# Moving the stores of the kept expert activations from the SP queue to the Activation queue

A Trainium2 kernel in raw Bass, reviewed for correctness before it was run.

## The reference

~~~python
import jax, jax.numpy as jnp
from jax import lax
import numpy as np
D_MODEL = 1024
BATCH = 1
SEQ = 512
DEPTH = 1
CHUNK = 64
MIX_WIDTH = D_MODEL
CONV_W = MIX_WIDTH // 2
LRU_W = MIX_WIDTH - CONV_W
N_CONV_HEADS = 8
N_LRU_HEADS = 8
CONV_HD = CONV_W // N_CONV_HEADS
LRU_HD = LRU_W // N_LRU_HEADS
SHORT_CONV_K = 3
LRU_CONV_K = 4
LRU_C = 8.0
N_IN = 3 * CONV_W + 2 * LRU_W
PEER_HEADS = 8
PEER_TOPK = 16
N_KEYS = 128
N_EXPERTS = N_KEYS * N_KEYS
PEER_DK = 128
PEER_DK_HALF = PEER_DK // 2
PEER_BLOCK = 128
EPS = 1e-6
def rmsnorm(x, g):
    x32 = x.astype(jnp.float32)
    y = x32 * lax.rsqrt(jnp.mean(x32 * x32, axis=-1, keepdims=True) + EPS)
    return y.astype(x.dtype) * g
def head_rmsnorm(y, g, n_heads):
    b, s, w = y.shape
    yh = y.reshape(b, s, n_heads, w // n_heads).astype(jnp.float32)
    yh = yh * lax.rsqrt(jnp.mean(yh * yh, axis=-1, keepdims=True) + EPS)
    return yh.reshape(b, s, w).astype(y.dtype) * g
def modulate(h, shift, scale):
    return h * (1.0 + scale[:, None, :]) + shift[:, None, :]
def causal_dwconv(x, w):
    k_w = w.shape[0]
    s = x.shape[1]
    xp = jnp.pad(x, ((0, 0), (k_w - 1, 0), (0, 0)))
    out = xp[:, 0:s] * w[0]
    for k in range(1, k_w):
        out = out + xp[:, k:k + s] * w[k]
    return out
def rg_lru(xr, w_r, b_r, w_i, b_i, lam):
    b, s, _ = xr.shape
    xh = xr.reshape(b, s, N_LRU_HEADS, LRU_HD)
    r = jax.nn.sigmoid(jnp.einsum('bshi,hij->bshj', xh, w_r) + b_r).astype(jnp.float32)
    i = jax.nn.sigmoid(jnp.einsum('bshi,hij->bshj', xh, w_i) + b_i).astype(jnp.float32)
    log_a = -LRU_C * r * jax.nn.softplus(-lam.astype(jnp.float32))
    a = jnp.exp(log_a)
    u = jnp.sqrt(-jnp.expm1(2.0 * log_a)) * (i * xh.astype(jnp.float32))
    def combine(e1, e2):
        a1, b1 = e1
        a2, b2 = e2
        return a1 * a2, a2 * b1 + b2
    _, h = lax.associative_scan(combine, (a, u), axis=1)
    return h.reshape(b, s, LRU_W).astype(xr.dtype)
def peer(h, w_q, sub_keys, expert_u, expert_v):
    b, s, d = h.shape
    t = b * s
    hb = h.reshape(t // PEER_BLOCK, PEER_BLOCK, d)
    kk = PEER_TOPK * PEER_TOPK
    def block(xb):
        p = xb.shape[0]
        q = (xb @ w_q).reshape(p, PEER_HEADS, 2, PEER_DK_HALF)
        sc = jnp.einsum('phcd,hcnd->phcn', q, sub_keys).astype(jnp.float32)
        top_s, top_i = lax.top_k(sc, PEER_TOPK)
        cand_s = (top_s[:, :, 0, :, None] + top_s[:, :, 1, None, :]).reshape(p, PEER_HEADS, kk)
        cand_i = (top_i[:, :, 0, :, None] * N_KEYS + top_i[:, :, 1, None, :]).reshape(p, PEER_HEADS, kk)
        best_s, best_pos = lax.top_k(cand_s, PEER_TOPK)
        idx = jnp.take_along_axis(cand_i, best_pos, axis=-1)
        g = jax.nn.softmax(best_s, axis=-1)
        u_sel = expert_u[idx]
        act = jax.nn.gelu(jnp.einsum('phkd,pd->phk', u_sel, xb), approximate=False)
        coef = (g * act.astype(jnp.float32)).astype(xb.dtype)
        return jnp.einsum('phk,phkd->pd', coef, expert_v[idx])
    return lax.map(block, hb).reshape(b, s, d)
def first_inputs(seed: int = 0) -> dict:
    key = jax.random.key(seed)
    ks = jax.random.split(key, 24)
    f32 = jnp.float32
    L = DEPTH
    def nrm(k, shape, scale):
        return jax.random.normal(k, shape, f32) * scale
    a8 = jax.random.uniform(ks[13], (L, N_LRU_HEADS, LRU_HD), f32, 0.9, 0.999)
    a_base = a8 ** (1.0 / LRU_C)
    lru_lambda = jnp.log(a_base) - jnp.log1p(-a_base)
    return {
        "x": nrm(ks[0], (BATCH, SEQ, D_MODEL), 1.0),
        "c": nrm(ks[1], (BATCH, D_MODEL), 1.0),
        "w_ada": nrm(ks[2], (L, D_MODEL, 6 * D_MODEL), 0.5 * D_MODEL ** -0.5),
        "b_ada": nrm(ks[3], (L, 6 * D_MODEL), 0.02),
        "norm1_g": 1.0 + nrm(ks[4], (L, D_MODEL), 0.02),
        "w_in": nrm(ks[5], (L, D_MODEL, N_IN), D_MODEL ** -0.5),
        "conv_a_w": nrm(ks[6], (L, SHORT_CONV_K, CONV_W), SHORT_CONV_K ** -0.5),
        "conv_b_w": nrm(ks[7], (L, LRU_CONV_K, LRU_W), LRU_CONV_K ** -0.5),
        "conv_b_b": nrm(ks[8], (L, LRU_W), 0.02),
        "w_r": nrm(ks[9], (L, N_LRU_HEADS, LRU_HD, LRU_HD), LRU_HD ** -0.5),
        "b_r": nrm(ks[10], (L, N_LRU_HEADS, LRU_HD), 0.02),
        "w_i": nrm(ks[11], (L, N_LRU_HEADS, LRU_HD, LRU_HD), LRU_HD ** -0.5),
        "b_i": nrm(ks[12], (L, N_LRU_HEADS, LRU_HD), 0.02),
        "lru_lambda": lru_lambda,
        "gn_a": 1.0 + nrm(ks[14], (L, CONV_W), 0.02),
        "gn_b": 1.0 + nrm(ks[15], (L, LRU_W), 0.02),
        "w_out": nrm(ks[16], (L, MIX_WIDTH, D_MODEL), MIX_WIDTH ** -0.5),
        "norm2_g": 1.0 + nrm(ks[17], (L, D_MODEL), 0.02),
        "w_q": nrm(ks[18], (L, D_MODEL, PEER_HEADS * PEER_DK), D_MODEL ** -0.5),
        "sub_keys": nrm(ks[19], (L, PEER_HEADS, 2, N_KEYS, PEER_DK_HALF), PEER_DK_HALF ** -0.5),
        "expert_u": nrm(ks[20], (L, N_EXPERTS, D_MODEL), D_MODEL ** -0.5),
        "expert_v": nrm(ks[21], (L, N_EXPERTS, D_MODEL), PEER_HEADS ** -0.5),
        "final_g": 1.0 + nrm(ks[22], (D_MODEL,), 0.02),
    }
def first_block(x, c, w_ada, b_ada, norm1_g, w_in, conv_a_w, conv_b_w, conv_b_b,
              w_r, b_r, w_i, b_i, lru_lambda, gn_a, gn_b, w_out,
              norm2_g, w_q, sub_keys, expert_u, expert_v, final_g):
    c_act = jax.nn.silu(c)
    for l in range(DEPTH):
        ada = c_act @ w_ada[l] + b_ada[l]
        sh1, sc1, g1, sh2, sc2, g2 = jnp.split(ada, 6, axis=-1)
        h = modulate(rmsnorm(x, norm1_g[l]), sh1, sc1)
        z = h @ w_in[l]
        gate_b, gate_c, xa, xr, gr = jnp.split(
            z, [CONV_W, 2 * CONV_W, 3 * CONV_W, 3 * CONV_W + LRU_W], axis=-1)
        y_a = gate_b * causal_dwconv(gate_c * xa, conv_a_w[l])
        xr = causal_dwconv(xr, conv_b_w[l]) + conv_b_b[l]
        y_b = rg_lru(xr, w_r[l], b_r[l], w_i[l], b_i[l], lru_lambda[l]) * jax.nn.gelu(gr)
        y = jnp.concatenate([head_rmsnorm(y_a, gn_a[l], N_CONV_HEADS),
                             head_rmsnorm(y_b, gn_b[l], N_LRU_HEADS)], axis=-1) @ w_out[l]
        x = x + g1[:, None, :] * y
        h = modulate(rmsnorm(x, norm2_g[l]), sh2, sc2)
        x = x + g2[:, None, :] * peer(h, w_q[l], sub_keys[l], expert_u[l], expert_v[l])
    return rmsnorm(x, final_g)
Q_BLOCK = 128
A_HEADS = 8
A_HEAD_DIM = 64
A_WIDTH = A_HEADS * A_HEAD_DIM
B_HEADS = 8
B_Q_RANK = 256
B_KV_RANK = 128
B_NOPE = 64
B_ROPE = 32
B_V_DIM = 64
B_WIDTH = B_HEADS * B_V_DIM
ROPE_BASE = 10000.0
FFN_HIDDEN = 2816
NORM_EPS = 1e-6
NEG_INF = -1e30
IN_SIZES = (A_WIDTH, A_WIDTH, A_WIDTH, A_HEADS, B_Q_RANK, B_KV_RANK, B_ROPE, D_MODEL, D_MODEL)
IN_WIDTH = 3 * A_WIDTH + A_HEADS + B_Q_RANK + B_KV_RANK + B_ROPE + 2 * D_MODEL
def rms_norm(x, g):
    xf = x.astype(jnp.float32)
    y = xf * lax.rsqrt(jnp.mean(xf * xf, axis=-1, keepdims=True) + NORM_EPS)
    return (y * g.astype(jnp.float32)).astype(x.dtype)
def rope_cos_sin(positions):
    half = B_ROPE // 2
    inv_freq = ROPE_BASE ** (-jnp.arange(half, dtype=jnp.float32) / half)
    ang = positions.astype(jnp.float32)[..., None] * inv_freq
    return jnp.cos(ang), jnp.sin(ang)
def apply_rope(x, cos, sin):
    xf = x.astype(jnp.float32)
    x1, x2 = jnp.split(xf, 2, axis=-1)
    out = jnp.concatenate([x1 * cos - x2 * sin, x2 * cos + x1 * sin], axis=-1)
    return out.astype(x.dtype)
def to_blocks(t):
    b, s = t.shape[0], t.shape[1]
    return t.reshape((b, s // Q_BLOCK, Q_BLOCK) + t.shape[2:]).swapaxes(0, 1)
def from_blocks(t):
    t = t.swapaxes(0, 1)
    return t.reshape((t.shape[0], t.shape[1] * t.shape[2]) + t.shape[3:])
def forgetting_attention(q, k, v, log_f):
    s_len = q.shape[1]
    nb = s_len // Q_BLOCK
    scale = A_HEAD_DIM ** -0.5
    c = jnp.cumsum(log_f, axis=1)
    c_keys = c.transpose(0, 2, 1)
    k_pos = jnp.arange(s_len)
    def one_block(args):
        i, q_i, c_i = args
        q_pos = i * Q_BLOCK + jnp.arange(Q_BLOCK)
        s = jnp.einsum('bqhd,bkhd->bhqk', q_i, k, preferred_element_type=jnp.float32) * scale
        bias = c_i.transpose(0, 2, 1)[..., :, None] - c_keys[..., None, :]
        mask = k_pos[None, :] <= q_pos[:, None]
        s = jnp.where(mask, s + bias, NEG_INF)
        p = jax.nn.softmax(s, axis=-1).astype(v.dtype)
        return jnp.einsum('bhqk,bkhd->bqhd', p, v)
    out = lax.map(one_block, (jnp.arange(nb), to_blocks(q), to_blocks(c)))
    return from_blocks(out)
def latent_attention(q_nope, q_rope, k_nope, k_rope, v):
    s_len = q_nope.shape[1]
    nb = s_len // Q_BLOCK
    scale = (B_NOPE + B_ROPE) ** -0.5
    k_chunk = jnp.arange(s_len) // CHUNK
    def one_block(args):
        i, qn, qr = args
        q_chunk = (i * Q_BLOCK + jnp.arange(Q_BLOCK)) // CHUNK
        s = (jnp.einsum('bqhd,bkhd->bhqk', qn, k_nope, preferred_element_type=jnp.float32)
             + jnp.einsum('bqhr,bkr->bhqk', qr, k_rope, preferred_element_type=jnp.float32))
        s = jnp.where(k_chunk[None, :] <= q_chunk[:, None], s * scale, NEG_INF)
        p = jax.nn.softmax(s, axis=-1).astype(v.dtype)
        return jnp.einsum('bhqk,bkhd->bqhd', p, v)
    out = lax.map(one_block, (jnp.arange(nb), to_blocks(q_nope), to_blocks(q_rope)))
    return from_blocks(out)
def hybrid_mixer(xn, cos, sin, w_in, b_forget, q_a_norm_g, w_q_up, kv_a_norm_g, w_kv_up,
                 w_branch_a, w_branch_b, b_gate, w_out):
    bsz, s_len, _ = xn.shape
    splits = [int(v) for v in np.cumsum(IN_SIZES)[:-1]]
    proj = xn @ w_in
    qa, ka, va, fa, cq, ckv, kr, ga, gb = jnp.split(proj, splits, axis=-1)
    qa = qa.reshape(bsz, s_len, A_HEADS, A_HEAD_DIM)
    ka = ka.reshape(bsz, s_len, A_HEADS, A_HEAD_DIM)
    va = va.reshape(bsz, s_len, A_HEADS, A_HEAD_DIM)
    log_f = jax.nn.log_sigmoid((fa + b_forget).astype(jnp.float32))
    ya = forgetting_attention(qa, ka, va, log_f).reshape(bsz, s_len, A_WIDTH)
    qb = (rms_norm(cq, q_a_norm_g) @ w_q_up).reshape(bsz, s_len, B_HEADS, B_NOPE + B_ROPE)
    q_nope, q_rope = qb[..., :B_NOPE], qb[..., B_NOPE:]
    q_rope = apply_rope(q_rope, cos[:, :, None, :], sin[:, :, None, :])
    kv = (rms_norm(ckv, kv_a_norm_g) @ w_kv_up).reshape(bsz, s_len, B_HEADS, B_NOPE + B_V_DIM)
    k_nope, vb = kv[..., :B_NOPE], kv[..., B_NOPE:]
    k_rope = apply_rope(kr, cos, sin)
    yb = latent_attention(q_nope, q_rope, k_nope, k_rope, vb).reshape(bsz, s_len, B_WIDTH)
    gate_a = jax.nn.sigmoid(ga + b_gate[:D_MODEL])
    gate_b = jax.nn.sigmoid(gb + b_gate[D_MODEL:])
    merged = gate_a * (ya @ w_branch_a) + gate_b * (yb @ w_branch_b)
    return merged @ w_out
def swiglu(xn, w_gate, w_up, w_down):
    return (jax.nn.silu(xn @ w_gate) * (xn @ w_up)) @ w_down
def second_inputs(seed: int = 0) -> dict:
    key = jax.random.key(seed)
    ks = jax.random.split(key, 20)
    f32 = jnp.float32
    def w(k, shape, fan_in):
        return jax.random.normal(k, shape, f32) * (fan_in ** -0.5)
    def gain(k, shape):
        return 1.0 + 0.05 * jax.random.normal(k, shape, f32)
    x = jax.random.normal(ks[0], (BATCH, SEQ, D_MODEL), f32)
    offsets = jax.random.randint(ks[1], (BATCH, 1), 0, 100000, dtype=jnp.int32)
    positions = offsets + jnp.arange(SEQ, dtype=jnp.int32)[None, :]
    return {
        "x": x,
        "positions": positions,
        "norm_mix_g": gain(ks[2], (DEPTH, D_MODEL)),
        "w_in": w(ks[3], (DEPTH, D_MODEL, IN_WIDTH), D_MODEL),
        "b_forget": jax.random.uniform(ks[4], (DEPTH, A_HEADS), f32, 1.0, 5.0),
        "q_a_norm_g": gain(ks[5], (DEPTH, B_Q_RANK)),
        "w_q_up": w(ks[6], (DEPTH, B_Q_RANK, B_HEADS * (B_NOPE + B_ROPE)), B_Q_RANK),
        "kv_a_norm_g": gain(ks[7], (DEPTH, B_KV_RANK)),
        "w_kv_up": w(ks[8], (DEPTH, B_KV_RANK, B_HEADS * (B_NOPE + B_V_DIM)), B_KV_RANK),
        "w_branch_a": w(ks[9], (DEPTH, A_WIDTH, D_MODEL), A_WIDTH),
        "w_branch_b": w(ks[10], (DEPTH, B_WIDTH, D_MODEL), B_WIDTH),
        "b_gate": 0.02 * jax.random.normal(ks[11], (DEPTH, 2 * D_MODEL), f32),
        "w_out": w(ks[12], (DEPTH, D_MODEL, D_MODEL), D_MODEL),
        "norm_ffn_g": gain(ks[13], (DEPTH, D_MODEL)),
        "w_ffn_gate": w(ks[14], (DEPTH, D_MODEL, FFN_HIDDEN), D_MODEL),
        "w_ffn_up": w(ks[15], (DEPTH, D_MODEL, FFN_HIDDEN), D_MODEL),
        "w_ffn_down": w(ks[16], (DEPTH, FFN_HIDDEN, D_MODEL), FFN_HIDDEN),
        "norm_final_g": gain(ks[17], (D_MODEL,)),
    }
def second_block(x, positions, norm_mix_g, w_in, b_forget, q_a_norm_g, w_q_up, kv_a_norm_g,
              w_kv_up, w_branch_a, w_branch_b, b_gate, w_out, norm_ffn_g, w_ffn_gate,
              w_ffn_up, w_ffn_down, norm_final_g):
    cos, sin = rope_cos_sin(positions)
    h = x
    for l in range(DEPTH):
        xn = rms_norm(h, norm_mix_g[l])
        h = h + hybrid_mixer(xn, cos, sin, w_in[l], b_forget[l], q_a_norm_g[l], w_q_up[l],
                             kv_a_norm_g[l], w_kv_up[l], w_branch_a[l], w_branch_b[l],
                             b_gate[l], w_out[l])
        hn = rms_norm(h, norm_ffn_g[l])
        h = h + swiglu(hn, w_ffn_gate[l], w_ffn_up[l], w_ffn_down[l])
    return rms_norm(h, norm_final_g)
def setup_inputs(seed=0):
    out = dict(first_inputs(seed))
    for name, value in second_inputs(seed + 1).items():
        if name != "x":
            out[name + "_2"] = value
    return out
def reference(
    x, c, w_ada, b_ada, norm1_g, w_in, conv_a_w, conv_b_w, conv_b_b, w_r, b_r, w_i, b_i,
    lru_lambda, gn_a, gn_b, w_out, norm2_g, w_q, sub_keys, expert_u, expert_v, final_g,
    positions_2, norm_mix_g_2, w_in_2, b_forget_2, q_a_norm_g_2, w_q_up_2, kv_a_norm_g_2,
    w_kv_up_2, w_branch_a_2, w_branch_b_2, b_gate_2, w_out_2, norm_ffn_g_2, w_ffn_gate_2,
    w_ffn_up_2, w_ffn_down_2, norm_final_g_2,
):
    x = first_block(
        x, c, w_ada, b_ada, norm1_g, w_in, conv_a_w, conv_b_w, conv_b_b, w_r, b_r, w_i, b_i,
        lru_lambda, gn_a, gn_b, w_out, norm2_g, w_q, sub_keys, expert_u, expert_v, final_g,
    )
    return second_block(
        x, positions_2, norm_mix_g_2, w_in_2, b_forget_2, q_a_norm_g_2, w_q_up_2, kv_a_norm_g_2,
        w_kv_up_2, w_branch_a_2, w_branch_b_2, b_gate_2, w_out_2, norm_ffn_g_2, w_ffn_gate_2,
        w_ffn_up_2, w_ffn_down_2, norm_final_g_2,
    )
_drawn_inputs = setup_inputs
def setup_inputs(seed=0):
    import zlib
    import numpy as np
    out = dict(_drawn_inputs(seed))
    spreads = {}
    factors = {'norm1_g': 4.772,
     'conv_b_b': 2.77,
     'b_r': 8.0,
     'b_i': 8.0,
     'gn_a': 8.0,
     'gn_b': 8.0,
     'norm2_g': 6.252,
     'norm_mix_g_2': 3.368,
     'q_a_norm_g_2': 8.0,
     'kv_a_norm_g_2': 8.0,
     'b_gate_2': 8.0,
     'norm_ffn_g_2': 6.956}
    for name, (base, spread) in spreads.items():
        noise = np.random.default_rng([zlib.crc32(name.encode()), seed]).standard_normal(out[name].shape)
        drawn = base * np.exp(spread * noise) if base else spread * noise
        out[name] = __import__('jax').numpy.asarray(drawn.astype(out[name].dtype))
    for name, factor in factors.items():
        out[name] = (out[name] * factor).astype(out[name].dtype)
    return out
~~~

## The kernel before

This version passed the check below.

Parts that the change does not touch are left out, as marked.

~~~python
import math
from contextlib import ExitStack
import numpy as np
import concourse.bass as bass
from concourse import mybir
F32 = mybir.dt.float32
F32R = mybir.dt.float32r
I32 = mybir.dt.int32
U32 = mybir.dt.uint32
ALU = mybir.AluOpType
ACT = mybir.ActivationFunctionType
AX_X = mybir.AxisListType.X
P = 128
T = 512
D = 1024
KD = D // P
TB = T // P
EPS = 1e-6
NEG = -1e30
BLOCK = KD * P
HEADS = 8
HEAD_DIM = 64
LRU_C = 8.0
TOPK = 16
N_KEYS = 128
GROUP = 8
N_GROUPS = N_KEYS // GROUP
AHEAD = 15
KEPT = AHEAD - 1
HALF = GROUP // 2
N_HOT = 2
TOK = 16
QUADS = P // 4
PICKED = P
DT = T - PICKED
ROWS = 6
SCATTERED = 1
WIDE = 4
U_LOWS = 8
KEY_STEP = 256
LATE_ADA = 40
CANDIDATES = WIDE * TOPK + (TOPK - WIDE) * WIDE
ROUTE_STEPS = HEADS + HEADS // 2 + 1 + 4 + 2
ROPE = 32
NOPE = 64
FFN_TILES = 22
ATT_SCALE_A = HEAD_DIM ** -0.5
MASKED = 3 * ROPE + TB
ATT_SCALE_B = (NOPE + ROPE) ** -0.5
N_BANKS = 7
RAW = 3
SPLIT = 3
RING = 4
N_EARLY = 16
ROW_BLOCKS = 8
ROWS_AT = 256
TOGETHER = 2
HEAD_SUMS = 16
COLUMNS = [("b_ada", 48), ("norm1", 8), ("conv_a", 12), ("conv_b", 16), ("conv_bias", 4), ("b_r", 4),
# ... lines 60 to 62 left out
COLUMN_AT = {}
# ... lines 64 to 67 left out
N_COLUMNS = _at
CONSTS = [("ones", 128), ("head_pick", 2), ("ident", 128), ("iota", 128), ("causal", 128), ("pick", 8),
          ("iota16", 16)]
CONST_AT = {}
# ... lines 72 to 75 left out
N_CONSTS = _at
# ... lines 77 to 119 left out
def weight_plan():
    plan = [("w_in", i) for c in range(4) for i in (12 + c, 16 + c)]
    plan += [("w_in", i) for c in range(4) for i in (4 + c, 8 + c, c)]
    plan += [("w_out", i) for i in range(KD)] + [("w_q", i) for i in range(HEADS)]
    plan += [("expert_u", i) for i in range(AHEAD * GROUP)]
    for g in MIX_ORDER:
        if g >= KEPT and g + 1 < N_GROUPS:
            plan += [("expert_u", i) for i in range((g + 1) * GROUP, (g + 2) * GROUP)]
        plan += [("expert_v", i) for i in range(g * KD, (g + 1) * KD)]
# ... lines 129 to 138 left out
MIX_ORDER = list(range(KEPT, N_GROUPS)) + list(range(KEPT))
PLAN = weight_plan()
BLOCK_AT = {name: n for n, name in enumerate(PLAN)}
POOL_LOW = set(range(TOGETHER, BLOCK_AT["expert_u", U_LOWS])) \
# ... lines 143 to 145 left out
HALVES = (slice(0, T // 2), slice(T // 2, T))
# ... lines 147 to 154 left out
def build(nc, a, out_cols, values, counting):
    with ExitStack() as ctx:
        def sb(name, shape, dt=F32, scope=ctx):
            return scope.enter_context(nc.sbuf_tensor(name, shape, dt))
        def sem(name):
            return ctx.enter_context(nc.semaphore(name))
# ... lines 161 to 180 left out
        stage_stored = [signal(f"stage{i}_stored", 16) for i in range(2)]
        hidden_stored = [signal(f"hidden{i}_stored", 16) for i in range(2)]
        hidden_landed = [signal(f"hidden{i}_landed", 16) for i in range(2)]
        weight_landed = [signal(f"weight{i}_landed", 16) for i in range(2)]
        position_landed = signal("position_landed", 16)
# ... lines 186 to 196 left out
        bank_pairs = [ctx.enter_context(nc.psum_tensor(f"bank_pair{i}", [P, 2, T], F32)) for i in range(2)]
        banks = Banks([ctx.enter_context(nc.psum_tensor(f"bank{i}", [P, T], F32)) for i in range(N_BANKS - 4)], bank_pairs)
        stat_bank = ctx.enter_context(nc.psum_tensor("bank_stat", [P, T], F32))
# ... lines 200 to 257 left out
        scope = ExitStack()
        hidden = [sb("hidden0", [P, GROUP, DT], F32, scope)]
        over = ExitStack()
        last_lo = sb("last_lo", [P, GROUP, DT], F32R, over)
        over.close()
        hidden.append(sb("hidden1", [P, GROUP, DT], F32, scope))
        row_at = sb("row_at", [P, HEADS * TOPK], U32, scope)
        row_share = sb("row_share", [P, HEADS * TOPK], F32, scope)
# ... lines 266 to 307 left out
        hidden_store = nc.dram_tensor("hidden_store", [KEPT, P, GROUP, DT], F32, kind="Internal")
        coef_store = nc.dram_tensor("expert_coefs", [N_GROUPS * P * DT * GROUP, 1], F32, kind="Internal")
        coefs = coef_store[:].rearrange("(g p s j t) o -> g p s j (t o)", g=N_GROUPS, p=P, s=DT // TOK, j=GROUP)
        x_store = nc.dram_tensor("x_store", [P, KD, T], F32, kind="Internal")
        rot_store = nc.dram_tensor("rotated_queries", [MASKED, HEADS, T], F32, kind="Internal")
        gate_store = nc.dram_tensor("gate_store", [P, 16, T], F32, kind="Internal")
# ... lines 314 to 396 left out
        ADA_ROWS = {0: 0, 1: 1, 3: 2, 4: 3, 8: 4, 9: 5, 11: 6, 12: 7}
# ... lines 398 to 402 left out
        ADA_AT = {column: j for j, column in enumerate(ADA_ORDER) if column is not None}
        ADA_BEFORE = {j: max([i for i in range(j) if ADA_ORDER[i] is not None], default=None) for j in range(48)}
# ... lines 405 to 410 left out
        PAIR = {}
        for i, g in enumerate(MIX_ORDER):
            second = N_GROUPS - 1 - KEPT
            PAIR[g] = (i - second + 1) % 2 if i >= second else 0
        PAIR[MIX_ORDER[-1]] = 2
        SLOTS = [(i, k) for i in range(N_GROUPS - 1) for k in range(KD)]
        ROWS_IN_U = 42
        ROW_STEPS = {}
        for q in range(ROWS_IN_U):
            ROW_STEPS.setdefault(("u", 84 + 6 * q // 7), []).append(q)
        ROWS_EARLY = ROWS_IN_U
        for n in range(GROUP):
            ROW_STEPS[0, "u", n] = list(range(ROWS_EARLY, ROWS_EARLY + 1 + (n >= 2)))
            ROWS_EARLY = ROW_STEPS[0, "u", n][-1] + 1
        for q in range(ROWS_EARLY, 2 * HEADS * TOPK):
            ROW_STEPS.setdefault(SLOTS[(q - ROWS_EARLY) * len(SLOTS) // (2 * HEADS * TOPK - ROWS_EARLY)], []).append(q)
        def beside_u(g):
            return KEPT <= g < N_GROUPS - 1
        HELD = [g for g in MIX_ORDER if not beside_u(g)]
        def held_bank(k):
            return banks["held", k] if k < N_BANKS else stat_bank
        STEPS = HEADS * TB // 2 + 3
        GATE_AT = [{2 * n: [(n, 0)] for n in range(8)}, {}]
# ... lines 434 to 448 left out
        UNITS = [(kind, h, i) for kind in (0, 1) for h in range(HEADS) for i in range(TB)]
        block_over = {}
        ROUTED_AT = [[None] * HEADS + [0, 0, 1, 2, 2, 3, 4, 4, 5, 7, 8],
# ... lines 452 to 454 left out
        TURNED_AT = {ROUTED_AT[tb][-1] + 1: tb for tb in range(SCATTERED, TB - 1)}
        in_order = [(tb, quad) for tb in range(SCATTERED, TB - 1) for quad in range(QUADS)]
        HOT_AT = {}
        for tb, quad in in_order:
            HOT_AT.setdefault(28 + 44 * (tb - SCATTERED) + 11 * quad // 8, []).append((tb, quad))
        TWO_BEFORE = dict(zip(in_order[N_HOT:], in_order))
        OWN_AT = 10
        LATE_LOAD_AT = {12 + 10 * n: LATE_ADA + n for n in range(48 - LATE_ADA)}
        LATE_ADA_AT = {15 + 10 * n: LATE_ADA + n for n in range(48 - LATE_ADA)}
        TABLE_AT = 97
# ... lines 465 to 469 left out
        def tensor():
            M = nc.tensor
# ... lines 472 to 692 left out
            def place(tb, quad):
# ... lines 694 to 700 left out
                pe.also(("place", (tb, quad)), ("place", tb, quad))
            for j in range(AHEAD * GROUP):
                if j in TURNED_AT:
                    turn_chosen(TURNED_AT[j])
# ... lines 705 to 856 left out
            def att_values(head_no):
                kind, h = divmod(head_no, HEADS)
                bank = take(("att_values", head_no))
                M.wait_ge(*dve["att_turn", head_no * TB + 3])
# ... lines 861 to 966 left out
        def scalar():
            S = nc.scalar
# ... lines 969 to 1085 left out
            def head_hi(tiles):
                for c in tiles:
                    S.wait_ge(*dve["y_scaled", c])
                    if c == 0:
                        S.wait_ge(*pe["in", 19])
                    S.activation(y_hi[c], temporary(c), ACT.Identity, bias=0.0).then_inc(*act.inc(("y_hi", c)))
            head_squares([4, 5, 6, 7])
            gate_copy(3)
            head_expand([4, 5, 6, 7])
            head_hi([4, 5, 6, 7])
            split_hi(18 + 3)
            head_squares([0, 1, 2])
            split_hi(19 + 3)
            head_expand([0, 1, 2])
            head_hi([0, 1, 2])
            head_squares([3])
            head_expand([3])
            head_hi([3])
            def x_squares(name, k):
                if k > 2:
                    S.wait_ge(*pool[name + "_added", k - 2])
                S.activation(scaled[:, 0, :] if k == 0 else square[:, k % 2, :], x[:, k, :], ACT.Square) \
                    .then_inc(*act.inc((name + "_square", k)))
                if k == KD - 2:
                    load_sqrt(name)
            for k in range(KD - 1):
                split_hi(BLOCK_AT["w_out", k] + 3)
                S.wait_ge(*dve["x1", k])
                if k == 0:
                    S.wait_ge(*dve["y_lo", 0])
                    S.wait_ge(*pool["y_lo", 1])
                if k == 1:
                    S.wait_ge(*pool["y_lo", 3])
                if k == 2:
                    S.wait_ge(*dve["y_lo", 2])
                x_squares("x1", k)
            split_hi(BLOCK_AT["w_out", KD - 1] + 3)
            S.wait_ge(*pool["x1_added", KD - 3])
            def h2_high(t, k):
                S.wait_ge(*dve["h2_scaled", t, k])
                S.activation(h_hi[:, k, HALVES[t]], temporary(k)[:, HALVES[t]], ACT.Identity, bias=ada[:, 24 + k:25 + k]) \
                    .then_inc(*act.inc(("h2_hi", t, k)))
            square_half("x1", 0)
            root_half("x1", 0)
            square_half("x1", 1)
            h2_high(0, 0)
            root_half("x1", 1)
            for k in range(1, KD):
                h2_high(0, k)
            split_hi(BLOCK_AT["w_q", 0] + 3)
            for k in range(KD):
                h2_high(1, k)
            for h in range(HEADS + 1):
                if h < HEADS:
                    split_hi(BLOCK_AT["w_q", h] + 3)
                    S.wait_ge(*pe["q", h])
                    if h < 2:
                        S.wait_ge(*dve["h2_lo", 1, 4 + h])
                    if h >= 2:
                        S.wait_ge(*pe["score", h - 2, 1])
                    S.activation(q_tile[:, h % 2, :], banks["q", h][:], ACT.Copy).then_inc(*act.inc(("q", h)))
                    if h == 2:
                        S.activation(c_late[:], c_act[:], ACT.Copy).then_inc(*act.inc("c_late"))
                if h:
                    for c in range(2):
                        S.wait_ge(*pe["score", h - 1, c])
                        S.activation(scores[:, :, h - 1, c, :], banks["score", h - 1, c][:].rearrange("p (t n) -> p t n", t=TB),
                                     ACT.Copy).then_inc(*act.inc(("score", h - 1, c)))
            def hidden_gelu(j):
                g, n = divmod(j, GROUP)
                split_hi(BLOCK_AT["expert_u", j] + 3)
                S.wait_ge(*pe["u", j])
                if 2 <= g <= KEPT and n in (0, HALF):
                    S.wait_ge(*hidden_stored[g % 2][g - 2, n])
                if g > KEPT + 1 and n == 0:
                    S.wait_ge(*dve["mix_lo", g - 2, GROUP - 1])
                if g == KEPT + 1 and n in (0, HALF):
                    S.wait_ge(*hidden_stored[g % 2][g - 2, n])
                if j == 0:
                    S.wait_ge(*dve["scale2"])
                S.activation(hidden[g % 2][:, n, :], banks["u", j][:, 0:DT], ACT.Gelu).then_inc(*act.inc(("u", j)))
            def own_tokens():
                S.wait_ge(*dve["routed", 0])
                for c in range(2):
                    S.wait_ge(*pe["own_x", c])
                    S.activation(own[:, c * T:(c + 1) * T], banks["own_x", c][:], ACT.Copy).then_inc(*act.inc(("own_x", c)))
            def row_gelu():
                S.wait_ge(*dve["row", HEADS * TOPK - 1])
                S.activation(row_coef[:], row_coef[:], ACT.Gelu).then_inc(*act.inc("row_gelu"))
            def soften(tb):
                w = chosen[:, 2, :].rearrange("p (h s) -> p h s", h=HEADS)
                S.wait_ge(*dve["shifted", tb])
                S.activation(w, w, ACT.Exp).then_inc(*act.inc(("softened", tb)))
            def turned(tb):
                S.wait_ge(*pe["turn", tb])
                S.activation(route_hi[tb % 2][:], banks["turn", tb][:, 2 * P:3 * P], ACT.Copy).then_inc(*act.inc(("route_hi", tb)))
                S.activation(chosen_t[tb % 2][:].rearrange("p n t -> p (n t)"), banks["turn", tb][:, 0:3 * P], ACT.Copy) \
                    .then_inc(*act.inc(("turn", tb)))
            def placed(tb, quad):
                t0 = 4 * quad
                at, s = t0 % TOK, (tb * P + t0) // TOK
                if at == 0 and s >= SCATTERED * (P // TOK) + 2:
                    S.wait_ge(*stage_stored[s % 2][s - 2])
                if at == 0 and s == SCATTERED * (P // TOK) + 1:
                    S.wait_ge(*pe["score", HEADS - 1, 1])
                S.wait_ge(*pe["place", tb, quad])
                S.activation(placed_at(tb, quad), placed_part(tb, quad, 0), ACT.Copy).then_inc(*act.inc(("placed", tb, quad)))
            def weigh_hot(tb, quad):
                S.wait_ge(*dve["hot", tb, quad])
                if (tb, quad) in TWO_BEFORE:
                    S.wait_ge(*pe["place", TWO_BEFORE[tb, quad]])
                for t in range(4):
                    at = slice(4 * quad + t, 4 * quad + t + 1)
                    for part, w in enumerate((route_hi[tb % 2][:, at].bitcast(F32), route_lo[tb % 2][:, at])):
                        S.activation(hot_weight[quad % N_HOT][:, t, part, :], hot[quad % N_HOT][:, 1, t, :].bitcast(F32), ACT.Copy, scale=w) \
                            .then_inc(*act.inc(("hot_weight", tb, quad) if (t, part) == (3, 1) else ("hot_weight", tb, quad, t, part)))
            for j in range(AHEAD * GROUP):
                for tb in range(TB):
                    if ROUTED_AT[tb][-2] == j:
                        soften(tb)
                if j in TURNED_AT:
                    turned(TURNED_AT[j])
                split_hi(BLOCK_AT["expert_u", j] + 3)
                for tb, quad in HOT_AT.get(j, ()):
                    weigh_hot(tb, quad)
                for tb, quad in HOT_AT.get(j - 1, ()):
                    placed(tb, quad)
                if j == OWN_AT:
                    own_tokens()
                hidden_gelu(j)
            S.wait_ge(*stage_stored[0][DT // TOK - 2])
            S.wait_ge(*stage_stored[1][DT // TOK - 1])
            def mix_hi(i, n):
                if i >= len(MIX_ORDER):
                    return
                g = MIX_ORDER[i]
                S.wait_ge(*dve["mixed", g, n])
                if n == 0 and i:
                    for pair_over in [MIX_ORDER[b] for b in range(i) if PAIR[MIX_ORDER[b]] == PAIR[g]][-1:]:
                        S.wait_ge(*pe["v", pair_over, KD - 1])
                    if PAIR[g] and not PAIR[MIX_ORDER[i - 1]]:
                        S.wait_ge(*pe["u", N_KEYS - 1])
                S.activation(mixed[PAIR[g]][0][:, n, 0:DT], hidden[g % 2][:, n, :], ACT.Copy).then_inc(*act.inc(("mix_hi", g, n)))
            for i, g in enumerate(MIX_ORDER):
                if beside_u(g):
                    for n in range(GROUP):
                        hidden_gelu((g + 1) * GROUP + n)
                        if n >= 2:
                            mix_hi(i, n - 2)
                    for n in range(GROUP - 2, GROUP):
                        mix_hi(i, n)
                for k in range(KD):
                    split_hi(BLOCK_AT["expert_v", g * KD + k] + 3)
                    if not (KEPT <= g < N_GROUPS - 2):
                        mix_hi(i + 1, k)
                    if HEADS * TOPK in ROW_STEPS.get((i, k), ()):
                        row_gelu()
                    if i == len(MIX_ORDER) - 2 and k == KD - 1:
                        S.wait_ge(*dve["angle"])
                        S.activation(table[:], table[:], ACT.Sin).then_inc(*act.inc("sine"))
                    if i == len(MIX_ORDER) - 1:
                        S.wait_ge(*dve["x2", g, k])
                        if k == 0:
                            S.wait_ge(*pe["v", MIX_ORDER[i - 1], KD - 1])
                        S.activation(h_hi[:, k, :], x[:, k, :], ACT.Copy, scale=gain_mix[:, k:k + 1]) \
                            .then_inc(*act.inc(("h3_hi", k)))
                        for s in range(2):
                            first = k == 0
                            if k > 1:
                                S.wait_ge(*pool["x2_added", s, k - 1])
                            S.activation(scaled[:, s, :] if first else square[:, s, :], x[:, k, :], ACT.Square,
                                         scale=col("final", k) if s else 1.0).then_inc(*act.inc(("x2_square", s, k)))
                        if k == KD - 2:
                            load_sqrt("x2")
            split_hi(BLOCK_AT["w_small2", 0] + 3)
            split_hi(BLOCK_AT["w_latent2", 0] + 3)
            S.wait_ge(*pe["x2_sum", 1])
            root("x2_root", 0, TB, D)
            S.wait_ge(*dve["x2_new"])
            S.activation(r_new, r_new, ACT.Sqrt, bias=col("eps"), scale=1.0 / D).then_inc(*act.inc("x2_new"))
            split_hi(BLOCK_AT["w_latent2", 1] + 3)
            S.wait_ge(*pe["h_scale"])
            S.activation(h_scale[:], banks["h_scale"][:], ACT.Copy).then_inc(*act.inc("h_scale"))
            split_hi(BLOCK_AT["w_latent2", 2] + 3)
            for t in range(2):
                S.wait_ge(*dve["latent", t])
                S.activation(square[:, t, :], latent[:, t, :], ACT.Square).then_inc(*act.inc(("latent_square", t)))
            def hi_of_latent(n):
                S.wait_ge(*dve["latent_scaled", n])
                if n == 2:
                    for k in range(4, KD):
                        S.wait_ge(*x_put_aside[k][k])
                S.activation(latent_hi[n], temporary(n % 2), ACT.Identity, bias=0.0).then_inc(*act.inc(("latent_hi", n)))
            def copy(key, dst, src, wait, scale=1.0):
                S.wait_ge(*wait)
                S.activation(dst, src, ACT.Copy, scale=scale).then_inc(*act.inc(key))
            for n in range(8):
                split_hi(BLOCK_AT["w_qk2", n] + 3)
                if n == 0:
                    S.wait_ge(*pe["q_sum"])
                    root("q_root", 12, TB, 2 * P)
                    S.wait_ge(*dve["latent", 2])
                    S.activation(square[:, 0, :], latent[:, 2, :], ACT.Square).then_inc(*act.inc(("latent_square", 2)))
                    S.wait_ge(*pe["kv_sum"])
                    root("kv_root", 16, TB, P)
                    S.wait_ge(*dve["forget_min"])
                    S.activation(forget[:, 1, :], forget[:, 1, :], ACT.Exp).then_inc(*act.inc("forget"))
                if n == 1:
                    for t in range(3):
                        hi_of_latent(t)
                for e in range(2):
                    h = 2 * (n % 4) + e
# ... lines 1298 to 1349 left out
            def att_copy(head_no):
                kind, h = divmod(head_no, HEADS)
                r, tile = hi_rows(h), 4 * kind + h // 2
                if head_no == 0:
# ... lines 1354 to 1443 left out
        def vector():
            V = nc.vector
# ... lines 1446 to 1806 left out
            def row_step(q):
                kind, c = divmod(q, HEADS * TOPK)
                row = rows[q % ROWS]
                if q == 0:
# ... lines 1811 to 1820 left out
                else:
                    V.wait_ge(*dve["row", q - 1])
                    V.scalar_tensor_tensor(row_sum, row, row_coef[:, c:c + 1], row_sum, ALU.mult, ALU.add) \
                        .then_inc(*dve.inc(("row", q)))
            for j in range(AHEAD * GROUP):
                for tb, quad in HOT_AT.get(j, ()):
                    make_hot(tb, quad)
# ... lines 1828 to 1844 left out
            def finish_mix():
                if late:
                    g, n = late.pop()
                    hi, lo = mixed[PAIR[g]]
                    V.wait_ge(*act["mix_hi", g, n])
                    low(("mix_lo", g, n), lo[:, n, 0:DT], hidden[g % 2][:, n, :], hi[:, n, 0:DT])
            def mix_tile(i, n):
                if i >= len(MIX_ORDER):
                    return
                g = MIX_ORDER[i]
                v = hidden[g % 2][:, n, :].rearrange("p (s t) -> p s t", t=TOK)
                if n == 0:
                    V.wait_ge(*weight_landed[g % 2][g, 1])
                if n in (0, HALF) and g < KEPT:
                    V.wait_ge(*hidden_landed[g % 2][g, n])
                if g >= KEPT:
                    V.wait_ge(*act["u", g * GROUP + n])
                V.tensor_tensor(v, v, weight[g % 2][:, :, n, :], ALU.mult).then_inc(*dve.inc(("mixed", g, n)))
# ... lines 1863 to 1866 left out
            for i, g in enumerate(MIX_ORDER):
# ... lines 1868 to 1876 left out
                for k in range(KD):
                    split_lo(BLOCK_AT["expert_v", g * KD + k] + 2)
                    if not (KEPT <= g < N_GROUPS - 2):
                        mix_tile(i + 1, k)
                    if beside_u(g):
# ... lines 1882 to 2158 left out
        def gpsimd():
            G = nc.gpsimd
# ... lines 2161 to 2204 left out
            def load_rows(q):
                kind, c = divmod(q, HEADS * TOPK)
                if q == 0:
                    G.wait_ge(*dve["routed", TB - 1])
# ... lines 2209 to 2231 left out
            def load_group(i):
                if i < len(MIX_ORDER):
# ... lines 2234 to 2237 left out
                    for part in range(2):
                        yield G.dma_start(weight[g % 2][:, part * half:(part + 1) * half].rearrange("p s j t -> p (s j t)"),
                                          coefs[g, :, part * half:(part + 1) * half].rearrange("p s j t -> p (s j t)")) \
                            .then_inc(*weight_landed[g % 2].inc((g, part)))
                    if g < KEPT:
                        G.wait_ge(*hidden_stored[g % 2][g, HALF])
                        for n in (0, HALF):
                            yield G.dma_start(hidden[g % 2][:, n:n + HALF, :], hidden_store[g, :, n:n + HALF, :]) \
                                .then_inc(*hidden_landed[g % 2].inc((g, n)))
            for _ in load_group(0):
# ... lines 2248 to 2272 left out
            for u, (kind, h, i) in enumerate(UNITS):
                p = prob[u % 4][:, 0:(i + 1) * P]
                G.wait_ge(*dve["att_sum", u])
                G.tensor_scalar(p, p, stats[:, u, 2:3], None, ALU.mult).then_inc(*pool.inc(("att_prob", u)))
            for m2 in range(4):
                split_lo(BLOCK_AT["w_branch_a", m2] + 2)
            for m2 in range(4):
                split_lo(BLOCK_AT["w_branch_b", m2] + 2)
            for k in range(KD):
                x_adds("x3", k, act["x3_square", k])
            for f in range(FFN_TILES):
                G.wait_ge(*act["silu", f])
                if f == 0:
                    G.wait_ge(*act["ffn_scale"])
                G.tensor_tensor(silu[:, f % 2, :], silu[:, f % 2, :], ffn_scale[:], ALU.mult).then_inc(*pool.inc(("silu", f)))
            for m in range(KD - 1):
                x_adds("x4", m, act["x4_square", m])
        def sync():
            Y = nc.sync
            loaded = [0]
            def load_weights(limit):
                while loaded[0] < min(limit, len(PLAN)):
                    n = loaded[0]
                    if n >= RAW:
                        Y.wait_ge(*lo_done(n - RAW))
                    Y.dma_start(w_raw[n % RAW][:, 0:block_width(n)], block_source(a, n)).then_inc(*raw_landed[n % RAW].inc(n))
                    loaded[0] += 1
            def load_ada(j):
                slot = ada_slot(j)
                before = [i for i in range(j) if ada_slot(i) == slot]
                if before:
                    Y.wait_ge(*ada_done(before[-1]))
                source = a["w_ada_rows"][ADA_ROWS[j]] if j in ADA_ROWS else a["w_ada"][ADA_ORDER[j] - 8]
                Y.dma_start(ada_source(j), source).then_inc(*ada_landed[slot].inc(j))
            zeroed = [0]
            def store_zeros():
                if zeroed[0] < SCATTERED * N_GROUPS:
                    tb, g = divmod(zeroed[0], N_GROUPS)
                    Y.dma_start(coefs[g, :, 8 * tb:8 * tb + 8].rearrange("p s j t -> p s (j t)"),
                                zeros[:].unsqueeze(1).broadcast_to([P, P // TOK, P])).then_inc(*zeros_stored[tb].inc(g))
                    zeroed[0] += 1
            Y.dma_start(columns[:], a["columns"]).then_inc(*columns_landed.inc("columns"))
            Y.dma_start(c_act[:], a["c_rows"]).then_inc(*c_landed.inc("c"))
            for k in range(KD):
                Y.dma_start(x[:, k, :], a["x"][:, k, :]).then_inc(*x_landed[k].inc(k))
            Y.dma_start(consts[:], a["consts"]).then_inc(*consts_landed.inc("consts"))
            for j in range(N_EARLY):
                load_ada(j)
                if j in (N_EARLY - 3, N_EARLY - 2):
                    load_weights(j - N_EARLY + 4)
            load_weights(3)
            load_ada(16)
            load_ada(17)
            load_ada(18)
            load_ada(19)
            load_weights(4)
            Y.dma_start(gate_w[:], a["w_lru_gates"]).then_inc(*gate_w_landed.inc("gate_w"))
            for c in range(4):
                load_weights(2 * c + 5)
                load_weights(2 * c + 6)
                for j in range(2):
                    load_ada(20 + 2 * c + j)
            for i in range(8, 20):
                load_weights(i + 5)
                if i == 8:
                    Y.wait_ge(*pool["zeros"])
                store_zeros()
                for j in {17: (28,), 18: (29, 30), 19: (31, 32)}.get(i, ()):
                    load_ada(j)
            for k in range(KD):
                load_weights(BLOCK_AT["w_out", k] + 5)
                store_zeros()
                for j in (range(33, 37) if k == 0 else (36 + k,) if k < 4 else ()):
                    load_ada(j)
            Y.wait_ge(*pe["out", KD - 1, 1])
            Y.wait_ge(*act["x1_square", KD - 1, 1])
            Y.wait_ge(*dve["gain2"])
            Y.dma_start(keys, a["keys"]).then_inc(*keys_landed.inc("keys"))
            for h in range(HEADS):
                load_weights(BLOCK_AT["w_q", h] + 5)
                store_zeros()
            def save_hidden(j):
                g, n = divmod(j - HALF, GROUP)
                if j % HALF == 0 and 0 <= g < KEPT:
                    Y.wait_ge(*act["u", j - 1])
                    Y.dma_start(hidden_store[g, :, n:n + HALF, :], hidden[g % 2][:, n:n + HALF, :]) \
                        .then_inc(*hidden_stored[g % 2].inc((g, n)))
            def store_stage(tb, quad):
                s = (tb * P + 4 * quad) // TOK
                Y.wait_ge(*dve["place", tb, quad])
                Y.dma_start(coefs[:, :, s, :, :].rearrange("g p j t -> p g (j t)"),
                            stage[s % 2][:].rearrange("p g j t -> p g (j t)")).then_inc(*stage_stored[s % 2].inc(s))
            for j in range(AHEAD * GROUP):
                for tb, quad in HOT_AT.get(j - 3, ()):
                    if 4 * quad % TOK == TOK - 4:
                        store_stage(tb, quad)
                load_weights(BLOCK_AT["expert_u", j] + 5)
                if j in LATE_LOAD_AT:
                    Y.wait_ge(*(pe["score", HEADS - 1, 1] if LATE_LOAD_AT[j] % 2 == 0 else dve["routed", 0]))
                    load_ada(LATE_LOAD_AT[j])
                if j == TABLE_AT - 6:
                    Y.wait_ge(*dve["gate2"])
                    Y.dma_start(position, a["positions"]).then_inc(*position_landed.inc("position"))
                save_hidden(j)
                store_zeros()
            save_hidden(AHEAD * GROUP)
            last = MIX_ORDER[-1]
            for k in range(KD):
                load_weights(BLOCK_AT["expert_v", last * KD + k] + 5)
                Y.wait_ge(*dve["x2", last, k])
                Y.dma_start(x_store[:, k, :], x[:, k, :]).then_inc(*x_put_aside[k].inc(k))
            load_weights(BLOCK_AT["w_latent2", 0] + 5)
            Y.wait_ge(*pe["small"])
            Y.dma_start(k_mask[:], a["mask_rows"][:, 1, :]).then_inc(*mask_landed.inc("mask"))
            Y.wait_ge(*dve["table"])
            for n in range(4):
                Y.dma_start(cosine[32 * n:32 * n + 32, :], table[64:96, :]).then_inc(*cosine_landed.inc(n))
            load_weights(BLOCK_AT["w_qk2", 3])
            Y.wait_ge(*cosine_landed[3])
            Y.wait_ge(*dve["k_turned"])
            Y.dma_start(table[64:96, :], table[96:128, :]).then_inc(*sine_landed.inc("sine"))
            def keys_twice(kind):
                for part in range(2):
                    Y.dma_start(key_hi[lo_rows(part), part::2, :].bitcast(F32), key_hi[hi_rows(part), part::2, :].bitcast(F32)) \
                        .then_inc(*k_twice[part].inc(kind))
            def store_gate(n):
                Y.wait_ge(*act["gate_2", n])
                Y.dma_start(gate_store[:, n, :], gate_tile(n)).then_inc(*gate_stored[n % 4].inc(n))
            load_weights(BLOCK_AT["w_v2", 0] + 4)
            Y.wait_ge(*act["qk_hi", 7])
            keys_twice(0)
            Y.wait_ge(*dve["rot_lo", 1])
            for n in range(4):
                r = slice(32 * n, 32 * n + 32)
                for i, part in enumerate((rot_hi, rot_lo, rot_hi)):
                    Y.dma_start(rot_store[32 * i:32 * i + 32, n::4, :], part[r, :, :].bitcast(F32)).then_inc(*rot_stored.inc((n, i)))
                load_weights(BLOCK_AT["w_v2", 0] + 5 + n)
            Y.dma_start(rot_store[96:MASKED, :, :], a["mask_rows"][:, 0, :].unsqueeze(1).broadcast_to([TB, HEADS, T])) \
                .then_inc(*rot_stored.inc("masks"))
            for n in range(8):
                load_weights(BLOCK_AT["w_gates2", n] + 4)
                store_gate(n)
            load_weights(BLOCK_AT["w_gates2", 10] + 1)
            Y.wait_ge(*act["kb", 3])
            keys_twice(1)
            Y.wait_ge(*pe["att_values", HEADS - 1])
            Y.wait_ge(*rot_stored["masks"])
            for i, tiles in enumerate((q_rot_a, q_rot_b)):
                Y.dma_start(tiles[0:MASKED, :, :].bitcast(F32), rot_store[:, 4 * i:4 * i + 4, :]).then_inc(*q_rot_landed[i].inc(i))
            for n in range(8, 16):
                load_weights(BLOCK_AT["w_gates2", n] + 4)
                store_gate(n)
            Y.wait_ge(*pe["att", 2 * HEADS * TB - 1])
            for n in range(12, 16):
                Y.wait_ge(*gate_stored[n % 4][n])
            for n in range(4):
                Y.dma_start(gates[:, 4 * n:4 * n + 4, :], gate_store[:, 4 * n:4 * n + 4, :]).then_inc(*gates_returned[n].inc(n))
            load_weights(BLOCK_AT["w_branch_a", 0] + 4)
            Y.wait_ge(*pe["att_values", 2 * HEADS - 1])
            for k in range(KD):
                Y.dma_start(x[:, k, :], x_store[:, k, :]).then_inc(*x_returned[k].inc(k))
            load_weights(len(PLAN))
            for t in range(2):
                for k in range(0, KD, 2):
                    Y.wait_ge(*dve["result", t, k + 1])
                    Y.dma_start(out_cols[:, k:k + 2, HALVES[t]], x[:, k:k + 2, HALVES[t]]).then_inc(*out_stored.inc((t, k)))
            Y.wait_ge(*out_stored[1, KD - 2])
        tensor()
        scalar()
        vector()
        gpsimd()
        sync()
def in_tiles(w):
    k, n = w.shape
    return w.reshape(k // P, P, n // P, P).transpose(2, 1, 0, 3).reshape(n // P, P, k)
def per_column(v):
    return np.asarray(v).reshape(-1, P).T
def constant_matrices():
    r = np.arange(P)
    m = {
        "ones": np.ones((P, P)),
        "head_pick": (r[:, None] // HEAD_DIM == np.arange(2)[None, :]),
        "ident": np.eye(P),
        "iota": np.broadcast_to(r[None, :], (P, P)),
        "causal": np.where(r[None, :] <= r[:, None], 0.0, NEG),
        "pick": (r[:, None] % 32 == np.arange(HEADS)[None, :]) & (r[:, None] < 64),
        "iota16": np.broadcast_to(np.arange(16)[None, :], (P, 16)),
# ... lines 2460 to 2530 left out
def kernel(**inputs):
# ... lines 2532 to 2535 left out
    for counting in (True, False):
        nc = bacc.Bacc("TRN2", target_bir_lowering=False, num_devices=1)
        aps = {k: nc.dram_tensor(f"in_{k}", v.shape, mybir.dt.from_np(v.dtype), kind="ExternalInput").ap()
               for k, v in arrays.items()}
        out = nc.dram_tensor("out_cols", (P, KD, T), F32, kind="ExternalOutput").ap()
# ... lines 2541 to 2545 left out
~~~

## The change

The change issues the DMAs that save finished halves of `hidden` to `hidden_store` from ScalarE, the engine that computes those halves, instead of from SP. SP then no longer stops at every fourth expert block to wait for a Gelu, so its weight loads and stage stores can run ahead. `save_hidden` keeps its guard, its slices and its `hidden_stored` signal. ScalarE calls it just before the next Gelu.

~~~diff
--- before.py
+++ after.py
@@ -1163,8 +1163,14 @@
                     S.wait_ge(*hidden_stored[g % 2][g - 2, n])
                 if j == 0:
                     S.wait_ge(*dve["scale2"])
                 S.activation(hidden[g % 2][:, n, :], banks["u", j][:, 0:DT], ACT.Gelu).then_inc(*act.inc(("u", j)))
+            def save_hidden(j):
+                g, n = divmod(j - HALF, GROUP)
+                if j % HALF == 0 and 0 <= g < KEPT:
+                    S.wait_ge(*act["u", j - 1])
+                    S.dma_start(hidden_store[g, :, n:n + HALF, :], hidden[g % 2][:, n:n + HALF, :]) \
+                        .then_inc(*hidden_stored[g % 2].inc((g, n)))
             def own_tokens():
                 S.wait_ge(*dve["routed", 0])
                 for c in range(2):
                     S.wait_ge(*pe["own_x", c])
@@ -1211,9 +1217,11 @@
                 for tb, quad in HOT_AT.get(j - 1, ()):
                     placed(tb, quad)
                 if j == OWN_AT:
                     own_tokens()
+                save_hidden(j)
                 hidden_gelu(j)
+            save_hidden(AHEAD * GROUP)
             S.wait_ge(*stage_stored[0][DT // TOK - 2])
             S.wait_ge(*stage_stored[1][DT // TOK - 1])
             def mix_hi(i, n):
                 if i >= len(MIX_ORDER):
@@ -2350,14 +2358,8 @@
             Y.dma_start(keys, a["keys"]).then_inc(*keys_landed.inc("keys"))
             for h in range(HEADS):
                 load_weights(BLOCK_AT["w_q", h] + 5)
                 store_zeros()
-            def save_hidden(j):
-                g, n = divmod(j - HALF, GROUP)
-                if j % HALF == 0 and 0 <= g < KEPT:
-                    Y.wait_ge(*act["u", j - 1])
-                    Y.dma_start(hidden_store[g, :, n:n + HALF, :], hidden[g % 2][:, n:n + HALF, :]) \
-                        .then_inc(*hidden_stored[g % 2].inc((g, n)))
             def store_stage(tb, quad):
                 s = (tb * P + 4 * quad) // TOK
                 Y.wait_ge(*dve["place", tb, quad])
                 Y.dma_start(coefs[:, :, s, :, :].rearrange("g p j t -> p g (j t)"),
@@ -2372,11 +2374,9 @@
                     load_ada(LATE_LOAD_AT[j])
                 if j == TABLE_AT - 6:
                     Y.wait_ge(*dve["gate2"])
                     Y.dma_start(position, a["positions"]).then_inc(*position_landed.inc("position"))
-                save_hidden(j)
                 store_zeros()
-            save_hidden(AHEAD * GROUP)
             last = MIX_ORDER[-1]
             for k in range(KD):
                 load_weights(BLOCK_AT["expert_v", last * KD + k] + 5)
                 Y.wait_ge(*dve["x2", last, k])
~~~

## The check

The check is the build for the chip, then a run in the instruction-level simulator with its race detector on. The run must end, and the outputs must be finite and agree with the reference within bounds. The ways it can end:

A. it passes
B. a data race: two accesses to the same memory (SBUF, PSUM or DRAM) that nothing orders, a PSUM bank conflict among them
C. a semaphore race: a wait that different increments can meet, or an increment or clear that is not ordered with a wait and can change what the wait sees
D. deadlock or hang: instructions wait on each other for ever, whether the build finds the cycle, the simulator stops, or the run times out
E. NaN or inf turns up in an output or on the way
F. wrong values: finite, but they differ from the reference by more than the check allows
G. a read of memory that was never written or still holds another tile's data, or an access out of bounds
H. the build refuses the kernel: no space, an operand or instruction that the hardware rules do not allow, or a check of the builder such as low-precision accumulation
I. the chip stops the program with an error

## The review, before the run

**Trips.** `save_hidden(j)` acts when `j % HALF == 0` and `0 <= g < KEPT`, with `divmod(j - 4, 8)`. So j=4 stores (0,0), j=8 stores (0,4), and so on to j=112, which stores (13,4). j=116 and j=120 give g=14 and do nothing, so the call after the loop is empty. That makes 28 stores, 14 per semaphore, with `inc` called in the same order as before. Both build passes see the same keys. `scalar()` now registers them where `sync()` did, and it already looked them up before `sync()` ran.

**RAW on `hidden`.** The DMA at j reads slices written by Gelus j-4 to j-1. `S.wait_ge(*act["u", j - 1])` precedes it, so the code does not rely on program order against a queued DMA. The awaited increment belongs to an earlier ScalarE instruction, so this wait cannot block for ever.

**WAR on `hidden`.** While (0,0) is being read, Gelus 4 to 7 write the other half and Gelus 8 to 15 write `hidden[1]`. The first overwrite is j=16, behind `S.wait_ge(*hidden_stored[g % 2][g - 2, n])`. That store was issued at j=4, earlier in the same stream. The (g-2,4) wait at j=20 refers to the store at j=8. Group 14 waits for group 12. Group 15, under `g == KEPT + 1`, waits for (13,0) and (13,4), issued at j=108 and j=112. Each awaited DMA precedes its wait in ScalarE order, so no cycle appears.

**Semaphore sharing.** (g,0) and (g,4) share a semaphore and can both be in flight when the first is awaited. At j=20 the store (2,0) is also issued before (0,4) is awaited. Both facts held in the passing version, where all increments came from one HWDGE queue. They still come from one HWDGE queue, in the same order. This place deserves the least trust.

**DRAM.** GpSimd reads `hidden_store[g]` only after `G.wait_ge(*hidden_stored[g % 2][g, HALF])`. Keys and counts are unchanged.

**Ordering that SP loses.** SP used to know `act["u", j-1]` at every fourth block, and another SP instruction might have leaned on that.
- At iteration j, `load_weights(... + 5)` loads block j+4 and waits `lo_done` of block j+1. The low part needs the high part, which ScalarE writes at iteration j-1, after Gelu j-2. SP therefore still knows `act["u", j-2]`.
- Late ada loads run at j=12, 22, ..., 82. At 12 the removed wait gave u7 and the `lo_done` wait gives u10. At 22 they give u19 and u20, and at 42 u39 and u40. At 52 the removed wait gave u47 and the `lo_done` wait gives u50. No load knows less.
- The position load at j=91 had u87 from the removed wait and has u89 from the `lo_done` wait, besides `dve["gate2"]`.
- `store_stage` waits `dve["place", tb, quad]`. VectorE may take only one PSUM tensor input (the Trainium skill, "PSUM — Partial Sum Buffer"). That fits ScalarE copying part 0 first and VectorE then adding part 1, so the wait should cover ScalarE's write. The VectorE code is hidden, but this path never depended on the Gelu wait.
- All 16 `store_zeros` stores are finished before the expert loop.

**Ordering that ScalarE loses.** Its `hidden_stored` waits used to carry SP's progress. `split_hi` of block j+2 needs that raw block to have landed, and SP issued it at iteration j-2, which is more recent than any store the old waits named.

**Build.** ScalarE may issue plain HWDGE copies (the Trainium skill, "DMA: Bandwidth & Descriptors"). The dtype is F32 on both sides, and each partition moves 4 × 384 × 4 = 6144 bytes. No call to `save_hidden` remains in `sync()`, and every name it uses is visible in `build`.

**Numerics.** No arithmetic changes, and neither do the layout or the stored values.

Chances: A 0.90, B 0.04, C 0.025, D 0.015, E 0.002, F 0.005, G 0.004, H 0.007, I 0.002.

Forecast: A

## The result

The version failed with a semaphore race.

~~~text
SemaphoreRace: Activation (I-13868) waits for semaphore $141 hidden0_stored >= 16, which can be met by Activation (I-13792) (incremented it to 16) and also by Activation (I-13816) (incremented it to 32): on hardware the wait may pass after either.
~~~

## The repair

A later version passed the same check. Against the failing version:

~~~diff
--- before.py
+++ after.py
@@ -1150,23 +1150,23 @@
                     for c in range(2):
                         S.wait_ge(*pe["score", h - 1, c])
                         S.activation(scores[:, :, h - 1, c, :], banks["score", h - 1, c][:].rearrange("p (t n) -> p t n", t=TB),
                                      ACT.Copy).then_inc(*act.inc(("score", h - 1, c)))
             def hidden_gelu(j):
                 g, n = divmod(j, GROUP)
                 split_hi(BLOCK_AT["expert_u", j] + 3)
                 S.wait_ge(*pe["u", j])
                 if 2 <= g <= KEPT and n in (0, HALF):
-                    S.wait_ge(*hidden_stored[g % 2][g - 2, n])
+                    S.wait_ge(*hidden_stored[g % 2][g - 2, HALF])
                 if g > KEPT + 1 and n == 0:
                     S.wait_ge(*dve["mix_lo", g - 2, GROUP - 1])
                 if g == KEPT + 1 and n in (0, HALF):
-                    S.wait_ge(*hidden_stored[g % 2][g - 2, n])
+                    S.wait_ge(*hidden_stored[g % 2][g - 2, HALF])
                 if j == 0:
                     S.wait_ge(*dve["scale2"])
                 S.activation(hidden[g % 2][:, n, :], banks["u", j][:, 0:DT], ACT.Gelu).then_inc(*act.inc(("u", j)))
             def save_hidden(j):
                 g, n = divmod(j - HALF, GROUP)
                 if j % HALF == 0 and 0 <= g < KEPT:
                     S.wait_ge(*act["u", j - 1])
                     S.dma_start(hidden_store[g, :, n:n + HALF, :], hidden[g % 2][:, n:n + HALF, :]) \
                         .then_inc(*hidden_stored[g % 2].inc((g, n)))
~~~

## Which parts matter

Each of these was run through the same check:

- only the part of the repair at lines 1159 to 1159 (from `S.wait_ge(*hidden_stored[g % 2][g - 2, n])`) of the failing version: failed with a semaphore race, as before
- only the part of the repair at lines 1163 to 1163 (from `S.wait_ge(*hidden_stored[g % 2][g - 2, n])`) of the failing version: failed with a semaphore race, as before

## Why

**The fault.** `save_hidden` puts both halves of a group on one semaphore, `hidden_stored[g % 2]`, and `hidden_gelu`, at the first Gelu that overwrites the tile, waits for the first half's count alone.

Each store adds 16 to its semaphore. On `hidden0_stored`, (0,0) counts to 16, (0,4) to 32, (2,0) to 48. The only wait shown for 16 on that semaphore is `S.wait_ge(*hidden_stored[g % 2][g - 2, n])` at j=16, where g=2 and n=0. ScalarE issues (0,0) at j=4 and (0,4) at j=8, so both precede that wait in its own stream. Nothing shown between j=4 and j=8 waits for (0,0) to finish.

Sharing a queue does not order the two completions. The Trainium skill ("DMA: Bandwidth & Descriptors") says that a DMA runs on up to 16 engines that finish independently, and that completion is not FIFO per issuing engine. A count of 16 can therefore include increments from (0,4). This is the tool's message: the increments "to 16" and "to 32" can both meet the wait.

**Why the move exposed it.** The semaphore and the waits are unchanged, so the lost order lies in what the old issuing stream and its queue gave. The likeliest account is an inference.

SP had weight loads between its stores. It issued (0,0) at iteration 4 and loaded expert block 9 at iteration 5. At iteration 8, before issuing (0,4), `load_weights` loaded block 12 behind `Y.wait_ge(*lo_done(n - RAW))`, the low part of block 9. So a load queued behind (0,0) had landed before (0,4) was issued. The page's strongly ordered increments make that evidence that (0,0) was done, if the load used the same engines.

The shown ScalarE code issues no other DMA on its queue. After the move, nothing there proves (0,0) finished.

**The repair.** Both changed lines wait for `[g - 2, HALF]`.
- At j=16 ScalarE now waits for 32, the sum of both stores. Store (2,0) is issued only at j=20, after that wait, so only both stores together can reach 32.
- Each later group up to 14 follows the same pattern.
- Group 15 has its own line. There (13,0) counts to 13 × 16 = 208 and (13,4) to 224. Both are issued, at j=108 and j=112, before the wait at j=120. The old wait for 208 had the same ambiguity.

This is a cure. The wait now covers every store that can have counted, and no group's pair is issued before the previous pair on that semaphore is known complete. The price is that the first Gelu of a group also waits for the second half's store.

Neither line suffices alone: each was run alone and failed with a semaphore race. With only the line 1163 part, the j=16 wait is unchanged. With only the line 1159 part, group 15's wait for 208 is left. The tool text of these two runs is not shown, so which wait each named is inferred.

At n = `HALF` the repaired wait repeats a value already awaited at n = 0. It adds no order; removing it is not run.

**Not settled.** No run shows which order the checker credited in the earlier version, and `lo_done`, `block_source` and `signal` are left out. ScalarE's own `split_hi` waits, which in that version may have awaited loads queued behind the stores on SP's queue, are another candidate. One semaphore per half, keeping the old ScalarE waits, would be another possible repair (not run).

## On a chip

By the page the fault can show on a chip, though the window looks narrow. The DMA page named above reports that, with two DMAs in flight on one semaphore, a wait passed before the earlier one had landed on trn2. Here, by the code, Gelus 16 to 19 could then overwrite `hidden[0]` while a lagging engine still read it for (0,0), spoiling `hidden_store`; no chip run is shown, and eight blocks of work separate the (0,4) store from that wait.

## The review in hindsight

The review reached the right place and passed it on an argument that does not hold: "Both facts held in the passing version, where all increments came from one HWDGE queue. They still come from one HWDGE queue, in the same order." Two things were assumed. One was that a shared queue orders completion increments, which the DMA page denies. The other was that the old queue gave no more order than the new one.

The review had the needed count in hand. It wrote that SP's load at iteration j "waits `lo_done` of block j+1", but used it only to ask which Gelu SP knows about. Asked of the stores, it shows that block 9, loaded after (0,0), had landed before (0,4) was issued. The shown `scalar()` code has no such load.

Writing out the counts 16 and 32, and asking which issued stores could make up 16 at j=16, would have shown the ambiguity before any run. The place was marked as deserving the least trust, yet C received 0.025.

The trip counts, the deadlock check and the check of SP's lost order are not contradicted by the runs.

## What to carry to other kernels

When DMAs move to another queue, check what ordered their completions on the old one, including unrelated loads issued behind them and awaited. For each wait on a semaphore shared by several DMAs, list the DMAs that may have been issued by the time it passes: if they can add up to more than the awaited value, the wait by itself does not show that a given one has landed, and some other order has to. Here waiting for the sum of all that may be in flight cured it. Giving each in-flight DMA its own semaphore is another way, and then check that each reader of several DMAs waits for each of them. Apply the fix at every wait of the pattern, since repairing one of the two here still failed.
